# A change to a kernel

A Trainium2 kernel in raw Bass. Each change is traced through the code before it is run; then its result is given, and at the end why.

## The inputs

From the reference program:

~~~python
D_MODEL = 1024
BATCH = 1
SEQ = 1024
DEPTH = 1
SSM_WIDTH = D_MODEL // 2
SSM_GROUP = 16
SSM_GROUPS = SSM_WIDTH // SSM_GROUP
SSM_STATE = 64
SSM_CHUNK_MAX = 512
DT_MIN = 1e-3
DT_MAX = 1e-1
ATTN_HEADS = 8
HEAD_DIM = 64
ATTN_WIDTH = ATTN_HEADS * HEAD_DIM
IDX_HEADS = 8
IDX_DIM = 64
IDX_SCALE = (IDX_HEADS * IDX_DIM) ** -0.5
TOPK_MAX = 256
Q_BLOCK = 128
RMS_EPS = 1e-6
IN_WIDTHS = (
    SSM_WIDTH,
    SSM_WIDTH,
    ATTN_WIDTH,
    HEAD_DIM,
    HEAD_DIM,
    ATTN_WIDTH,
    IDX_HEADS * IDX_DIM,
    IDX_DIM,
    IDX_HEADS,
    D_MODEL,
    D_MODEL,
)
IN_COLS = sum(IN_WIDTHS)
IN_SPLITS = tuple(int(s) for s in np.cumsum(IN_WIDTHS)[:-1])
D_MIX = 2 * D_MODEL
D_ATT = D_MIX // 2
ATT_HEAD_DIM = 64
ATT_HEADS = D_ATT // ATT_HEAD_DIM
ATT_STEPS = 128
DILATIONS = (1, 4, 16)
D_SSM = D_MIX - D_ATT
SSM_HEAD_DIM = 64
SSM_HEADS = D_SSM // SSM_HEAD_DIM
SSM_GROUPS_2 = 2
SSM_STATE_2 = 128
CONV_WIDTH = 4
CHUNK = 128
NORM_EPS = 1e-5
def setup_inputs(seed=0):
    out = dict(first_inputs(seed))
    for name, value in second_inputs(seed + 1).items():
        if name != "x":
            out[name + "_2"] = value
    return out
def setup_inputs(seed=0):
    import zlib
    import numpy as np
    out = dict(_drawn_inputs(seed))
    spreads = {}
    factors = {'norm_g': 8.0,
     'b_mod': 8.0,
     'a_re': 64.0,
     'a_im': 64.0,
     'b_re': 64.0,
     'b_im': 64.0,
     'c_re': 64.0,
     'c_im': 64.0,
     'log_dt': 64.0,
     'b_glu': 50.274,
     'conv_b_2': 3.46,
     'ln_b_2': 2.676}
    for name, (base, spread) in spreads.items():
        noise = np.random.default_rng([zlib.crc32(name.encode()), seed]).standard_normal(out[name].shape)
        drawn = base * np.exp(spread * noise) if base else spread * noise
        out[name] = __import__('jax').numpy.asarray(drawn.astype(out[name].dtype))
    for name, factor in factors.items():
        out[name] = (out[name] * factor).astype(out[name].dtype)
    return out
~~~

## The kernel

This version passes the check below. Parts that the changes do not touch are left out, as marked.

~~~python
from contextlib import ExitStack
import numpy as np
import concourse.bass as bass
from concourse import mybir
F32 = mybir.dt.float32
BF16 = mybir.dt.bfloat16
ALU = mybir.AluOpType
ACT = mybir.ActivationFunctionType
AX_X = mybir.AxisListType.X
P = 128
SEQ = 1024
D = 1024
KD = D // P
NT = SEQ // P
LOADW = 4096
# ... lines 16 to 24 left out
TOPK = 256
IDX_SCALE = 512.0 ** -0.5
ATTN_SCALE = 0.125
RMS_EPS = 1e-6
NORM_EPS = 1e-5
HEADS2 = 16
RES = 4
RUN = P // RES
FAR = 7 * RUN
WINDOW = FAR + 2 * P
CHUNK = 128
CONV_TILES = 12
ALPHA = 2.0 ** 0.25
SLOPES = [2.0 ** (-8.0 * (h + 1) / HEADS2) for h in range(HEADS2)]
BIG = 1.0e30
CAUSAL_FILL = -1.0e37
TAKEN = -3.0e38
TAKEN_LIMIT = -2.0e38
ROUND = 1.5 * 2.0 ** 23
TWO_PI = 2.0 * np.pi
PI2_A = 6.28125
PI2_B = float(np.float32(0.0019350051879882812))
PI2_C = TWO_PI - PI2_A - PI2_B
SIN_SCALE = 6.2831845
HALF_PI = float(np.float32(np.pi / 2))
def prefix(sizes):
    at, out = 0, {}
    for name, n in sizes:
        out[name] = slice(at, at + n)
        at += n
    return out, at
PARAMS, NPARAM = prefix([
    ("c", 8), ("normg", 8), ("bshift", 8), ("bscale", 8),
    ("ar", 16), ("ai", 16), ("ldt", 16), ("br", 256), ("bi", 256), ("cr", 256), ("ci", 256),
    ("dskip", 16), ("bglu", 8),
    ("convw", 48), ("convb", 12), ("dtb", 16), ("alog", 16), ("dskip2", 16), ("attg", 8), ("ssmg", 8)])
EARLY_PARAMS = 32
CONSTS, NCONST = prefix([
    ("ident", 128), ("ones", 128), ("tri", 128), ("step", 256), ("ahead_fill", 128), ("ahead_big", 128)])
def weight_plan():
    loads = ["qi", "q", "xa", "za", "ga0", "ga1", "gb0", "glu",
             "zb", "ao", "gb1", "gate0", "gate1", "bo", "out0", "out1", "xbc0", "xbc1", "xbc2", "zs0", "zs1"]
# ... lines 67 to 72 stand in the diff
EARLY_PAIR = 4
BETWEEN_TURNS = {4 * n + 2 * share: (EARLY_PAIR + n, share) for n in range(4) for share in (FIRST_HALF, SECOND_HALF)}
CHANNELS = (8, 10, 0, 1, 2, 3, 9, 11, 4, 5, 6, 7)
TURNED = [p for p, ch in enumerate(CHANNELS) if ch < 10]
OUT_ORDER = [(f"out{c}", 4 * half + t) for half in range(2) for c in range(2) for t in range(4)]
FIRST_ORDER = [("small", 0), ("small", 2), ("qi", 0), ("qi", 2), ("small", 1), ("small", 3), ("small", 4), ("small", 5),
               ("qi", 1), ("qi", 3)]
SMALL_COLS = 216
NORM_PARTS = ((0, 2), (2, 4), (4, 8))
MOD_ORDER = (0, 2, 1, 3)
MOD_COLS = 128
WARM_PRODUCTS = 10
def unit_plan():
    count = {"small": 6, "glu": 16, "ao": 16, "bo": 16, "gate0": 1, "gate1": 1}
    for j in range(8):
        count[f"pair{j}"] = len(PAIR_UNITS)
    units, first = [], {}
    for name in ["small"] + LOADS:
        first[name] = len(units)
        units += [(name, i) for i in range(count.get(name, 8))]
    units[0:len(FIRST_ORDER)] = FIRST_ORDER
    a = first["out0"]
    units[a:a + 16] = OUT_ORDER
    a = first["xbc0"]
    units[a:a + 4] = [("xbc0", i) for i in (0, 2, 1, 3)]
    a = first["xbc1"]
    first = {name: u + 3 * (u >= a) for name, u in first.items()}
    first["dt"] = a
    units[a:a] = [("dt", i) for i in range(3)]
    a = first["xbc2"]
    first = {name: u + (u >= a) for name, u in first.items()}
    first["sums"] = a
    units[a:a] = [("sums", 0)]
    return units, first
UNITS, FIRST = unit_plan()
WHOLE = {"small", "qi", "q", "gate0", "gate1"}
SPLIT_LOADS = [n for n in LOADS if n not in WHOLE]
LOW, HIGH = 0, 1
PRODUCTS = ((LOW, HIGH), (HIGH, LOW), (HIGH, HIGH))
WIDE_BANKS = 4
SPILLED = ("ga0", "ga1", "gb0", "gb1")
BESIDE = ((2, 2, 4), (4, 1, 4), (4, 1, 4), (4, 1, 4))
# ... lines 115 to 118 left out
def beside(b, place):
    start = FIRST["xa"] + 2 + sum(sum(n) for n in BESIDE[:b]) + sum(BESIDE[b][:place])
    end = FIRST["glu"] if place == 3 else start + BESIDE[b][place]
    return range(start, end)
def unit_bank(u):
    if UNITS[u][0] in ("gb1", "gate0", "gate1"):
        return 0
    if UNITS[u][0] in ("q", "zs0", "zs1"):
        return u % 2
    if UNITS[u][0] == "xa":
        return UNITS[u][1] % WIDE_BANKS
    if UNITS[u][0][:4] == "pair":
        return UNITS[u][1] % 2 if UNITS[u][0] == "pair0" else 0
    return (u + 2) % WIDE_BANKS
def bank_before(u):
    for v in range(u - 1, -1, -1):
        if unit_bank(v) == unit_bank(u):
            return v
    return None
def layer_kernel(nc, x, mods, first_weights, loads, params, consts, rows, alibi, out, x2_dram, gates_dram, q_dram, sums_dram):
    ctx = ExitStack()
    with ctx:
        def sb(name, shape):
            return ctx.enter_context(nc.sbuf_tensor(name, shape, F32))
        def sem(name):
            return ctx.enter_context(nc.semaphore(name))
        W = sb("W", [P, 2, LOADW])
        hT = sb("hT", [P, KD, SEQ])
        arena = sb("arena", [P, 31744])
        pk = sb("pk", [P, NPARAM])
        ck = sb("ck", [P, NCONST])
        small = sb("small", [P, 2816])
        ps = ctx.enter_context(nc.psum_tensor("ps", [P, 8, BANK], F32))
        def area(a, n, pattern=None, **k):
            v = arena[:, a:a + n]
            return v.rearrange(pattern, **k) if pattern else v
        def par(name):
            return pk[:, PARAMS[name]]
        def con(name):
            return ck[:, CONSTS[name]]
        cursor = [0]
        def parts(v):
            b = v.bitcast(BF16)
            names = "abc"[:len(v.shape) - 2]
            lead = " ".join(names)
            return b.rearrange(f"p {lead} (n two) -> p {lead} n two", two=2)
        def low(v):
            b = parts(v)
            return b[:, :, LOW] if len(v.shape) == 2 else b[:, :, :, LOW]
# ... lines 168 to 173 stand in the diff
            v = small[:, cursor[0]:cursor[0] + n]
            cursor[0] += n
            return v.rearrange(pattern, **k) if pattern else v
        ident, tri, ones = con("ident"), con("tri"), con("ones")
        mod_sum = [[area(28672 + 768 * m + 384 * c, 384) for c in range(2)] for m in range(4)]
        csil_wide = area(15872, KD * MOD_COLS, "p (k n) -> p k n", k=KD)
        still = area(16896, 512)
        small_w = area(26944, KD * SMALL_COLS, "p (k n) -> p k n", k=KD)
        square_junk = [area(24064 + 512 * t, 512).bitcast(BF16) for t in range(4)]
        XR0 = area(0, 8192, "p (t d) -> p t d", t=NT)
        h_whole = [area(11776 + 1024 * k, 1024) for k in range(4)] + [area(19968 + 1024 * k, 1024) for k in range(4)]
        SC = area(0, 4608)
        qiT = area(4608, 4096, "p (f t) -> p f t", f=4)
        yaT = qiT
        qT1 = qiT
        gbT = area(0, 8192, "p (f t) -> p f t", f=KD)
        kiT = area(8704, 1024)
        vwT = area(25920, 1024)
        kT1 = area(9728, 1024)
        vw = area(10752, 1024, "p (t c) -> p t c", t=NT)
        U = area(11776, 4096, "p (g c) -> p g c", g=PAIRS)
        mT = area(11776, 8192, "p (f t) -> p f t", f=KD)
        zaT = area(19968, 4096, "p (f t) -> p f t", f=4)
        flags = area(30208, 1024)
        running = area(8704, 1024)
        q_stage = [area(27136 + 512 * s, 512) for s in range(2)]
        stage = [area(8704, 512), area(9216, 512), area(31232, 512)]
        zbT = area(24064, 4096, "p (f t) -> p f t", f=4)
        ybT = zbT
        relu_sl = [area(24064 + 1024 * s, 1024) for s in range(2)]
        tmp = [area(28160 + 512 * s, 512) for s in range(4)]
        XR = area(0, 8192, "p (t d) -> p t d", t=NT)
        gate = area(8704, 1024)
        frow = area(9728, 1024)
        bgate = area(19968, 1024)
        x2_junk = [area(20992 + 1024 * s, 1024) for s in range(2)]
        BH = area(15872, 1024, "p (r g s q) -> p r g s q", r=2, g=BATCH_PAIRS, s=SUB)
        CE = area(16896, 2048, "p (r g s q) -> p r g s q", r=2, g=BATCH_PAIRS, s=8)
        BT = area(18944, 1024, "p (r g m) -> p r g m", r=2, g=BATCH_PAIRS)
        TP = area(24064, 512, "p (g m) -> p g m", g=BATCH_PAIRS)
        cosT = area(24576, 1024)
        sinT = area(25600, 1024)
# ... lines 216 to 279 left out
        s_w = [sem(f"weights_loaded{i}") for i in range(2)]
# ... lines 281 to 343 left out
        s_spill = [sem(f"gate_stored{i}") for i in range(3)]
        s_qst = [sem(f"query_stored{i}") for i in range(2)]
        s_qback = sem("queries_back")
        s_back = [sem(f"{n}_gate_back") for n in ("first", "second")]
        s_ht2 = sem("second_hT_written")
        s_dtv = sem("dt_vector")
        s_dtw = sem("dt_weights_kept")
        s_dta = sem("dt_scalar")
        s_conv = sem("channels_convolved")
        s_silu = sem("channels_activated")
        s_ct = sem("channels_transposed")
        s_xs = sem("channels_placed")
        s_sums = sem("decay_sums_stored")
        s_rows = [sem(f"decay_rows_loaded{i}") for i in range(2)]
        s_cume = sem("decay_sums_copied")
        s_csb = sem("chunk_scores_made")
        s_cbm = sem("chunk_scores_masked")
        s_rel = sem("decay_differences_made")
        s_xg = sem("scaled_inputs_ready")
        s_dec = sem("decays_ready")
        s_mt = sem("masked_products_ready")
        s_yd = sem("chunk_outputs_made")
        s_yo = sem("chunk_outputs_read")
        s_gated = sem("chunks_gated")
        s_nrm = {n: [sem(f"{n}_{w}") for w in names] for n, names in
                 (("ssm", ("squares", "mean", "root", "inverse", "transposed", "placed")),
                  ("att", ("squares", "mean", "root", "inverse")))}
        s_alibi = sem("alibi_loaded")
        s_ln = [sem(f"layernorm_{w}") for w in ("var", "root", "row")]
        s_out = sem("output_stored")
        s_att = [{w: sem(f"att1_{w}") for w in ("scores", "biased", "exp", "inverse", "scaled", "transposed",
                                                "weighted", "read")},
                 {w: sem(f"att2_{w}") for w in ("scores", "biased", "exp", "inverse", "scaled", "transposed", "copied",
                                                "weighted", "read")}]
        s_att[0]["copied"] = [sem(f"att1_copied{x}") for x in range(2)]
        block = ctx.enter_context(nc.Block())
        def unit_end(name):
            return max(u for u, (load, _) in enumerate(UNITS) if load == name) + 1
        def conv_ready(ct):
            i = {0: 2, 1: 3}.get(ct, 2 * (ct % 4) + 1)
            return FIRST[f"xbc{ct // 4}"] + i + 1
        def turns_of(p):
# ... lines 386 to 395 stand in the diff
            q = u - FIRST["ga0"]
            return q % 2, q // 2
        def sc_at(i):
            return SC[:, 64 * i * (i + 1):64 * i * (i + 1) + P * (i + 1)]
        def turned(n):
            return n % KD, n // KD
        def mod_weights(m):
            return W[:, m, :] if m < 2 else hT[:, 4 * m - 8:4 * m - 4, :].rearrange("p k t -> p (k t)")
        items1 = [(i, j, i, j) for i in range(NT) for j in range(HEADS1 // 2)]
        items2 = [(j, i, i, j) for j in range(HEADS2 // 2) for i in range(NT)]
        def pair_gate(j):
            return mixA[:, j, :] if j else y2_sum
        def groups_of(items):
            g, out_ = 0, []
            for it in items:
                blocks, mine = it[2] + 1, []
                for b in range(0, blocks, 4):
                    mine.append((g, b, min(4, blocks - b)))
                    g += 1
                out_.append(mine)
            return out_
        groups1 = groups_of(items1)
        def products(groups, m):
            return groups[m][-1][0] + 1
        def far_keys(i):
            return RUN * i if i >= 2 else 0
        def far_turned(i):
            return RUN * (i - i % 2) if i >= 2 else 0
        def window(i):
            return far_keys(i) + P * min(i + 1, 2)
        def near_place(i, back):
            return (i + 1 + back) % 2
        V_TURNS = {0: (0, "far"), 1: (0, "near")}
        for j in range(1, 8):
            V_TURNS[8 * j - 2], V_TURNS[8 * j - 1] = (j, "far"), (j, "near")
        item_group, v_group, groups_made = {}, {}, []
        count = 0
        for n in range(len(items2) + 2):
            if 1 <= n <= len(items2):
                item_group[n - 1] = count
                count += 1
            if n in V_TURNS:
                v_group[n] = count
                count += 1
            groups_made.append(count)
        FREE_BANK = 6
        def apart(i, b0, x):
            return i >= FREE_BANK and b0 > 0 and x == 0
        def turned_bank(i, b0, x):
            return 0 if apart(i, b0, x) else 6 + x
        @block.sync
        def _(sp):
            def load(n):
                if LOADS[n] in ("gate1", "bo"):
                    sp.wait_ge(s_gsum, 1 if LOADS[n] == "gate1" else 2)
                elif LOADS[n] == "out0":
                    sp.wait_ge(s_unit, unit_end("gb1"))
                elif n >= 2:
# ... lines 454 to 460 stand in the diff
                    sp.wait_ge(s_dec, m - 1)
                row = sums_dram[16 * c + 8 * g:16 * c + 8 * g + 8, :].rearrange("h l -> (h l)").unsqueeze(0).to_broadcast([P, 1024])
                nc.sync.dma_start(sums_rows[m % 2].rearrange("p h l -> p (h l)"), row).then_inc(s_rows[m % 2], 16)
            nc.sync.dma_start(pk[:, 0:EARLY_PARAMS], params[:, 0:EARLY_PARAMS]).then_inc(s_par, 16)
            def tokens(part):
                t0, t1 = NORM_PARTS[part]
                nc.sync.dma_start(XR0[:, t0:t1, :], x[t0 * P:t1 * P].rearrange("(t p) d -> p t d", p=P))\
                    .then_inc(s_x[part], 16)
            tokens(0)
            tokens(1)
            nc.sync.dma_start(ck[:, 0:256], consts[:, 0:256]).then_inc(s_con, 16)
            for m in MOD_ORDER[:2]:
                nc.sync.dma_start(mod_weights(m), mods[m]).then_inc(s_modw[m], 16)
            nc.sync.dma_start(small_w, first_weights.rearrange("p (k n) -> p k n", k=KD)).then_inc(s_smallw, 16)
            for m in MOD_ORDER[2:]:
                nc.sync.dma_start(mod_weights(m), mods[m]).then_inc(s_modw[m], 16)
            tokens(2)
            load(0)
            nc.sync.dma_start(pk[:, EARLY_PARAMS:], params[:, EARLY_PARAMS:]).then_inc(s_par2, 16)
            nc.sync.dma_start(ck[:, 256:], consts[:, 256:]).then_inc(s_con2, 16)
            for n in range(1, len(LOADS)):
                if LOADS[n] not in ("gate1", "bo", "out0"):
                    load(n)
                name = LOADS[n - 1]
                if name == "xbc2":
                    sp.wait_ge(s_cume, 1)
                    nc.sync.dma_start(sums_dram, sumsT).then_inc(s_sums, 16)
                    sp.wait_ge(s_sums, 16)
                    sums_row(0)
                    sums_row(1)
                if name == "zs0":
                    for m in range(2, 7):
                        sums_row(m)
                if name == "zs1":
                    for m in range(7, 16):
                        sums_row(m)
                if name == "q":
                    for i in range(8):
                        sp.wait_ge(s_free, FIRST["q"] + i + 1)
                        at_ = (i // 2) * SEQ + (i % 2) * 512
                        nc.sync.dma_start(q_dram[:, at_:at_ + 512], q_stage[i % 2]).then_inc(s_qst[i % 2], 16)
                if name == "zb":
                    for slot in range(2):
                        sp.wait_ge(s_qst[slot], 16 * 4)
                    nc.sync.dma_start(qT1.rearrange("p f t -> p (f t)"), q_dram).then_inc(s_qback, 16)
                if name in SPILLED:
                    for u in range(FIRST[name], unit_end(name)):
                        slot, _ = spill_slot(u)
                        at_ = (4 * int(name[2]) + UNITS[u][1] // 2) * SEQ + (UNITS[u][1] % 2) * 512
                        sp.wait_ge(s_free, u + 1)
                        nc.sync.dma_start(gates_dram[int(name[1] == "b"), :, at_:at_ + 512], stage[slot])\
                            .then_inc(s_spill[slot], 16)
                        if u == FIRST["gb1"] + 5:
                            load(LOADS.index("gate1"))
                    if name == "gb1":
                        load(LOADS.index("bo"))
                        load(LOADS.index("out0"))
            for t in range(NT):
                sp.wait_ge(s_ln[2], t + 1)
                nc.sync.dma_start(out[t * P:(t + 1) * P, :], res[:, t, :]).then_inc(s_out, 16)
            sp.wait_ge(s_out, 16 * NT)
        @block.gpsimd
        def _(pool):
            chain = [0]
            def link(ins):
                chain[0] += 1
                ins.then_inc(s_g, 1)
                pool.wait_ge(s_g, chain[0])
            def mult(o, a, b):
                return nc.gpsimd.tensor_tensor(o, a, b, ALU.mult)
# ... lines 531 to 540 stand in the diff
            pool.wait_ge(s_prv, 3)
            pool.wait_ge(s_par2, 16)
            pool.wait_ge(s_con2, 16)
            link(nc.gpsimd.memset(CE[:], 0.0))
            def output_blocks(b):
                gs = slice(BATCH_PAIRS * b, BATCH_PAIRS * (b + 1))
                cr = par("cr").rearrange("p (g q) -> p g q", g=PAIRS)[:, gs, :]
                ci = par("ci").rearrange("p (g q) -> p g q", g=PAIRS)[:, gs, :]
                if b:
                    pool.wait_ge(s_yps, b)
                for first, n in ((0, 3), (3, 2)):
                    t1, t2 = (area(31240 + 192 * w, 64 * n, "p (k g q) -> p k g q", k=n, g=BATCH_PAIRS) for w in range(2))
                    shape = [P, n, BATCH_PAIRS, PG]
                    er = pw[:, 0, first:first + n, gs].unsqueeze(3).to_broadcast(shape)
                    ei = pw[:, 1, first:first + n, gs].unsqueeze(3).to_broadcast(shape)
                    cr_, ci_ = (v.unsqueeze(1).to_broadcast(shape) for v in (cr, ci))
                    def place(r, half):
                        rows_, cols = slice(64 * half, 64 * half + 64), slice(PG * half, PG * half + PG)
                        dst = CE[rows_, r, :, 3 + first:3 + first + n, cols].rearrange("p g k q -> p k g q")
                        return nc.gpsimd.tensor_tensor(dst, t1[rows_], t2[rows_], ALU.subtract)
                    mult(t1, cr_, er)
                    link(mult(t2, ci_, ei))
                    for half in range(2):
                        last = place(0, half)
                    link(last)
                    mult(t1, cr_, ei)
                    link(mult(t2, ci_, er))
                    link(nc.gpsimd.tensor_scalar(t1, t1, -1.0, None, ALU.mult))
                    for half in range(2):
                        last = place(1, half)
                        if first:
                            last.then_inc(s_bhg, 1)
                        elif half:
                            link(last)
                pool.wait_ge(s_bhg, 2 * (b + 1))
            def turns(b):
                gs = slice(BATCH_PAIRS * b, BATCH_PAIRS * (b + 1))
                pool.wait_ge(*((s_hout, b) if b else (s_ixa, 6 * HEADS1)))
                turn = cosT.rearrange("p (g c) -> p g c", g=BATCH_PAIRS)
                link(mult(turn, con("step").unsqueeze(1).to_broadcast([P, BATCH_PAIRS, NCH]),
                          frac[:, gs].unsqueeze(2).to_broadcast([P, BATCH_PAIRS, NCH])))
                link(nc.gpsimd.tensor_scalar(sinT, cosT, ROUND, None, ALU.add))
                link(nc.gpsimd.tensor_scalar(sinT, sinT, ROUND, None, ALU.subtract))
                nc.gpsimd.tensor_tensor(sinT, cosT, sinT, ALU.subtract).then_inc(s_turn, 1)
                pool.wait_ge(s_turn, b + 1)
            def gelu_low(b):
                pool.wait_ge(s_ya, b + 1)
                v = yaT[:, b, :]
                nc.gpsimd.tensor_tensor(low(v), v, high(v), ALU.subtract).then_inc(s_yalow, 1)
# ... lines 590 to 608 left out
            for c in range(8):
# ... lines 610 to 615 left out
                nc.gpsimd.tensor_tensor(low(za), za, high(za), ALU.subtract).then_inc(s_comb, 1)
# ... lines 617 to 626 left out
            def gated_low(m):
# ... lines 628 to 630 left out
                nc.gpsimd.tensor_tensor(low(v), v, high(v), ALU.subtract).then_inc(s_yblow, 1)
# ... lines 632 to 639 left out
            for slot, times in enumerate((12, 12, 8)):
# ... lines 641 to 672 left out
            for name in ("xbc1", "xbc2", "zs0", "zs1"):
                split(name)
            split("pair0")
            split("woS0")
            split("woS1")
            split("pair1")
            def pair_done(j):
                if j:
                    pool.wait_ge(s_ysq, j + 1)
                    nc.gpsimd.tensor_tensor(y2_sum, y2_sum, pair_y, ALU.add).then_inc(s_yacc, 1)
                else:
                    pool.wait_ge(s_ysq, 1)
                for half in range(2):
                    pool.wait_ge(s_yg, 2 * j + half + 1)
                    v = mixA[:, j, half * 512:half * 512 + 512]
                    nc.gpsimd.tensor_tensor(low(v), v, high(v), ALU.subtract).then_inc(s_alow, 1)
                if j:
                    pool.wait_ge(s_yacc, j)
                pool.wait_ge(s_alow, 2 * j + 2)
            for j in range(8):
                if j >= 1:
                    pair_done(j - 1)
                if j == 7:
                    pool.wait_ge(s_unit, unit_end("pair7"))
                    pool.wait_ge(s_x2st, 16 * NT)
                    nc.gpsimd.dma_start(hT[:], x2_dram.rearrange("t p d -> p t d")).then_inc(s_xr, 16)
                split(f"pair{j + 2}" if j < 6 else f"woA{j - 6}")
            pair_done(7)
            pool.wait_ge(s_att[1]["weighted"], 32)
            nc.gpsimd.dma_start(lng, rows[2]).then_inc(s_row, 16)
            nc.gpsimd.dma_start(lnb, rows[3]).then_inc(s_row, 16)
            pool.wait_ge(s_xr, 32)
            for t in range(NT):
                nc.gpsimd.tensor_tensor(res[:, t, :], res[:, t, :], hT[:, t, :], ALU.add).then_inc(s_xadd, 1)
                pool.wait_ge(s_xadd, t + 1)
        @block.tensor
        def _(pe):
            mm = nc.tensor.matmul
            def operands(name, i):
                whole = name in WHOLE
                w = W[:, LOADS.index(name) % 2, :] if name in LOADS else None
# ... lines 714 to 719 stand in the diff
                    if whole:
                        return h_whole[k][:, t0:t0 + n]
                    return h_parts(k, t0, n) if tile is hT else parts(tile[:, k, t0:t0 + n])
                half = (i % 2) * 512
                full = slice(0, 512)
                if name == "dt":
                    return KD, [(full, lambda k: parts(dt_weights[:, k, :]), lambda k: acts(hT, k, half, 512))]
                if name[:4] == "gate":
                    return 1, [(full, lambda k: ones, lambda k: gate[:, 512 * int(name[4]):512 * int(name[4]) + 512])]
                if name == "small" and i < 2:
                    return KD, [(full, lambda k: weights(KD, k, P, 72), lambda k: acts(hT, k, half, 512))]
                if name == "small":
                    return KD, [(full, lambda k: weights(KD, k, 0, P), lambda k: acts(hT, k, half, 512))]
                if name == "glu":
                    c0 = (i % 2) * 512 + (i // 4) * P
                    h0 = ((i // 2) % 2) * 512
                    return 4, [(full, lambda k: weights(4, k, c0, P), lambda k: acts(yaT, k, h0, 512))]
                if name == "ao":
                    return 4, [(full, lambda k: weights(4, k, (i // 2) * P, P), lambda k: acts(zaT, k, half, 512))]
                if name == "bo":
                    h0 = (i // 8) * 512
                    return 4, [(full, lambda k: weights(4, k, (i % 8) * P, P), lambda k: acts(ybT, k, h0, 512))]
                if name in ("out0", "out1", "zs0", "zs1"):
                    src = mT if name[0] == "o" else hT
                    return KD, [(full, lambda k: acts(src, k, i * P, P), lambda k: weights(KD, k, 0, 512))]
                if name[:4] == "pair":
                    what, h = PAIR_UNITS[i]
                    c0 = P * "qkvz".index(what)
                    return KD, [(full, lambda k: weights(KD, k, c0, P), lambda k: acts(hT, k, h * 512, 512))]
                if name[:2] == "wo":
                    src = mixS if name[2] == "S" else mixA
                    return KD, [(full, lambda k: acts(src, k, i * P, P), lambda k: weights(KD, k, 0, 512))]
                return KD, [(full, lambda k: weights(KD, k, (i // 2) * P, P), lambda k: acts(hT, k, half, 512))]
            def unit(u, share=None):
                name, i = UNITS[u]
                n = LOADS.index(name) if name in LOADS else None
                whole = name in WHOLE
                if name[:4] == "gate":
                    pe.wait_ge(s_gsum, int(name[4]) + 1)
                elif (name, i) == ("small", 0) and share != 1:
                    pe.wait_ge(s_smallw, 16)
                elif (name, i) == ("dt", 0):
                    pe.wait_ge(s_dtw, 1)
                elif name in LOADS and i == 0 and share != 1:
                    if whole:
                        pe.wait_ge(s_w[n % 2], loads_done(n))
# ... lines 766 to 793 left out
                steps, pieces = operands(name, i)
                some = range(steps)
                if share is not None and len(pieces) == 1:
                    some = some[:steps // 2] if share == 0 else some[steps // 2:]
                elif share is not None:
                    pieces = pieces[:len(pieces) // 2] if share == 0 else pieces[len(pieces) // 2:]
                spans = [(piece, some) for piece in pieces]
                for (cols, lhs, rhs), span in spans:
                    for k in span:
# ... lines 803 to 806 left out
                        if whole:
                            last = mm(o, left, right, start=(k == 0), stop=(k == steps - 1))
                            continue
                        for a, b in PRODUCTS:
                            last = mm(o, left[:, :, a], right[:, :, b], start=(k == 0 and (a, b) == PRODUCTS[0]),
                                      stop=(k == steps - 1 and (a, b) == PRODUCTS[-1]))
# ... lines 813 to 817 left out
            def turn_tiles(src, rows_made, made, read, between):
                for n in range(16):
# ... lines 820 to 827 left out
                    last.then_inc(made, 1)
                    between(n)
            halves = (slice(0, DH), slice(DH, P))
            def pair_attention(sems, items, groups, q_of, k_of, v_of, tiles, filler):
# ... lines 832 to 843 left out
                for n in range(len(items) + 1):
# ... lines 845 to 858 left out
                    if n >= 1:
                        m = n - 1
                        for g, b0, nb in groups[m]:
# ... lines 862 to 874 left out
                            pending.append((m, g, b0, nb))
# ... lines 876 to 1030 left out
            for i in range(2, NT):
                for j in range(HEADS1 // 2):
# ... lines 1033 to 1035 left out
                    for a in range(0, keys, BANK):
                        e = min(a + BANK, keys)
                        for x, rows_ in enumerate((slice(0, 64), slice(64, 128))):
# ... lines 1039 to 1106 left out
            units("gate1")
# ... lines 1108 to 1163 left out
            ahead = FIRST["zs0"]
# ... lines 1165 to 1200 left out
            units("woS0")
            units("woS1")
# ... lines 1203 to 1207 left out
            pe.wait_ge(s_free, unit_end("woS1"))
            window_attention(s_att[1], items2, next_pair)
            pe.wait_ge(s_att[1]["read"], 32)
            wo = FIRST["woA0"]
# ... lines 1212 to 1224 left out
        def _(act):
            A = nc.scalar.activation
            chain = [0]
            def link(ins):
                chain[0] += 1
                ins.then_inc(s_a, 1)
                act.wait_ge(s_a, chain[0])
            def evac(u):
# ... lines 1233 to 1238 left out
                elif name == "small" and i < 4:
                    for tile, rows_ in ((kT1, slice(0, 64)), (kiT, slice(64, 128))):
                        for to in (slice(0, 64), slice(64, 128)):
                            last = A(tile[to, half], bank[rows_], ACT.Copy)
# ... lines 1243 to 1296 left out
                elif name in ("zs0", "zs1"):
# ... lines 1298 to 1312 left out
                elif name[:3] == "woS":
                    if name == "woS0" and i == 0:
# ... lines 1315 to 1396 left out
            for k in range(KD):
                A(h_parts(k, 0, SEQ)[:, :, HIGH], h_whole[k], ACT.Copy).then_inc(s_hhigh, 1)
# ... lines 1399 to 1447 left out
            evacs("gate1")
# ... lines 1449 to 1457 left out
            def x2_high(some):
                for n in some:
                    act.wait_ge(s_xt2, n + 1)
                    k, half = turned(n)
                    A(h_parts(k, half * 512, 512)[:, :, HIGH], ps[:, 4 + n % 4, :], ACT.Copy).then_inc(s_h2, 1)
# ... lines 1463 to 1476 left out
            def steps():
# ... lines 1478 to 1490 left out
            for ct in range(CONV_TILES):
                if ct == 4:
                    steps()
# ... lines 1494 to 1519 left out
            evac(FIRST["zs0"])
# ... lines 1521 to 1523 left out
            evac(FIRST["zs0"] + 1)
            differences(2)
            evac(FIRST["zs0"] + AHEAD)
# ... lines 1527 to 1533 left out
            for m in range(16):
# ... lines 1535 to 1540 left out
                if m + 1 < 16:
                    evac(FIRST["zs0"] + AHEAD + m + 1)
            for u in range(FIRST["zs0"] + AHEAD + 16, FIRST["pair0"] + EARLY_PAIR):
# ... lines 1544 to 1550 left out
            for n in range(16):
                act.wait_ge(s_nrm["ssm"][4], n + 1)
                k, half = turned(n)
                A(high(mixS[:, k, half * 512:half * 512 + 512]), ps[:, 4 + n % 4, :], ACT.Copy,
                  scale=par("ssmg")[:, k:k + 1]).then_inc(s_mixh, 1)
                between_turns(n)
            evacs("woS0")
            evacs("woS1")
# ... lines 1559 to 1574 left out
        def _(dve):
            chain = [0]
            V = nc.vector
            def link(ins):
                chain[0] += 1
                ins.then_inc(s_v, 1)
                dve.wait_ge(s_v, chain[0])
            def mult(o, a, b):
                return V.tensor_tensor(o, a, b, ALU.mult)
            def pair_attention(sems, items, groups, tiles, bias_of, close, between):
# ... lines 1585 to 1595 left out
                for n in range(len(items) + 1):
# ... lines 1597 to 1611 left out
                    if n < len(items):
                        dve.wait_ge(sems["exp"], 2 * n + 2)
                        two = slice((n % 2) * 2, (n % 2) * 2 + 2)
                        V.reciprocal(rden[:, two], den[:, two]).then_inc(sems["inverse"], 1)
# ... lines 1616 to 1619 left out
            def window_attention(sems, items, bias_of, close, extra):
                def copies(m):
                    i, g = items[m][2], item_group[m]
                    for x in range(2):
# ... lines 1624 to 1626 left out
                        to = at2["cols"][:, m % 2, x]
                        far = far_turned(i)
                        if far % P == 0:
                            cols = slice(0 if i else P, 2 * P + far)
                            V.tensor_copy(to[:, cols], ps[:, 6 + x, cols]).then_inc(sems["copied"], 1)
                        else:
                            whole = 2 * P + far - far % P
                            V.tensor_copy(to[:, 0:whole], ps[:, 6 + x, 0:whole])
                            V.tensor_copy(to[0:far % P, whole:whole + P], ps[0:far % P, 6 + x, whole:whole + P])\
# ... lines 1636 to 1646 left out
                for n in range(len(items) + 2):
# ... lines 1648 to 1662 left out
                    if n < len(items):
                        dve.wait_ge(sems["exp"], 2 * n + 2)
                        two = slice((n % 2) * 2, (n % 2) * 2 + 2)
                        V.reciprocal(rden[:, two], den[:, two]).then_inc(sems["inverse"], 1)
# ... lines 1667 to 1697 left out
            def scale_shift(q):
                cols = slice(4 * q, 4 * q + 4)
                dve.wait_ge(s_mcol, 2 * q + 2)
                made = [ps[:, r, :].rearrange("p (c n) -> p c n", n=MOD_COLS)[:, :, 0] for r in range(2)]
                V.tensor_tensor(shf[:, cols], made[0], par("bshift")[:, cols], ALU.add)
                link(V.tensor_tensor(sc1[:, cols], made[1], par("bscale")[:, cols], ALU.add))
# ... lines 1704 to 1721 left out
            V.tensor_tensor(low(dt_weights), dt_weights, high(dt_weights), ALU.subtract).then_inc(s_dtw, 1)
# ... lines 1723 to 1729 left out
            link(V.tensor_scalar(kk, kk, ROUND, None, ALU.subtract))
# ... lines 1731 to 1736 left out
            link(V.tensor_scalar(kk, kk, ROUND, None, ALU.subtract))
            V.tensor_tensor(frac, frac, kk, ALU.subtract)
# ... lines 1739 to 1745 left out
            for k, (a, b) in ((2, (1, 1)), (3, (2, 1)), (4, (2, 2))):
# ... lines 1747 to 1750 left out
                V.tensor_tensor(pw[:, 0, k, :], r1, r2, ALU.subtract)
# ... lines 1752 to 1758 left out
            link(V.tensor_scalar(kk, pw[:, 0, 1, :], 1.0, None, ALU.subtract))
# ... lines 1760 to 1764 left out
            link(V.tensor_tensor(th, th, aid, ALU.subtract))
# ... lines 1766 to 1775 left out
            link(V.tensor_tensor(bb[:, 0], t256[:, 0], t256[:, 1], ALU.subtract))
# ... lines 1777 to 1784 left out
            for k in range(KD):
                dve.wait_ge(s_hhigh, k + 1)
                v = h_parts(k, 0, SEQ)
                V.tensor_tensor(v[:, :, LOW], h_whole[k], v[:, :, HIGH], ALU.subtract).then_inc(s_hlow, 1)
# ... lines 1789 to 1798 left out
            def counts(levels):
                made = []
                for b, i in enumerate(COUNTED):
                    if b >= 2:
                        dve.wait_ge(s_v, made[b - 2])
# ... lines 1804 to 1806 left out
                    made.append(chain[0])
                dve.wait_ge(s_v, chain[0])
            def prepare_counts():
# ... lines 1810 to 1812 left out
                for b, i in enumerate(COUNTED):
# ... lines 1814 to 1817 left out
                for b, i in enumerate(COUNTED):
# ... lines 1819 to 1849 left out
            for b in range(4):
# ... lines 1851 to 1857 left out
                for r in range(2):
                    mult(t1, b_[r], er)
                    link(mult(t2, b_[1 - r], ei))
                    for half in range(2):
                        rows_, cols = slice(64 * half, 64 * half + 64), slice(PG * half, PG * half + PG)
                        last = V.tensor_tensor(BH[rows_, r, :, :, cols], t1[rows_], t2[rows_], ALU.add if r else ALU.subtract)
# ... lines 1864 to 1884 left out
                link(V.tensor_tensor(gi, by_pair(rot_a), by_pair(rot_b), ALU.subtract))
# ... lines 1886 to 1895 left out
                V.tensor_tensor(gr, by_pair(rot_a), by_pair(rot_b), ALU.subtract).then_inc(s_hout, 1)
# ... lines 1897 to 1914 left out
            for b, i in enumerate(COUNTED):
                n = P * (i + 1)
                s_, f_, c_ = sc_at(i), flags[:, 0:n], running[:, 0:n]
                link(V.tensor_scalar(s_, s_, digits4[:, b:b + 1], sign4[:, b:b + 1], ALU.subtract, ALU.mult))
# ... lines 1919 to 1934 left out
            def split_out(name, pieces=(0, 8)):
                n = LOADS.index(name)
                dve.wait_ge(s_w[n % 2], loads_done(n))
                w = W[:, n % 2, 512 * pieces[0]:512 * pieces[1]]
                if pieces[1] == 8:
                    dve.wait_ge(s_pack, SPLIT_LOADS.index(name))
                last = V.tensor_tensor(low(w), w, high(w), ALU.subtract)
                if pieces[1] == 8:
                    last.then_inc(s_pack, 1)
            def gate_sums(item):
# ... lines 1945 to 1949 left out
                n = LOADS.index(f"gate{r}")
                v = gate[:, 512 * r:512 * r + 512]
                w = W[:, half_of(n), :].rearrange("p (k n) -> p k n", k=KD)[:, k, :]
                if k == 0:
                    dve.wait_ge(s_w[half_of(n)], loads_done(n))
# ... lines 1955 to 1962 left out
            for i in range(16):
                dve.wait_ge(s_comb, 25 + i)
                m = mT[:, i % 8, (i // 8) * 512:(i // 8) * 512 + 512]
                V.tensor_tensor(low(m), m, high(m), ALU.subtract).then_inc(s_mlow, 1)
                if 11 <= i < 15:
                    split_out("out1", (2 * i - 22, 2 * i - 20))
            dve.wait_ge(s_free, unit_end("gate1"))
# ... lines 1970 to 1981 left out
            def x2_low(some):
                for n in some:
# ... lines 1984 to 1986 left out
                    V.tensor_tensor(v[:, :, LOW], ps[:, 4 + n % 4, :], v[:, :, HIGH], ALU.subtract).then_inc(s_ht2, 1)
# ... lines 1988 to 1997 left out
            def steps():
# ... lines 1999 to 2013 left out
            for ct in range(CONV_TILES):
                if ct == 4:
                    steps()
                if ct == 8:
                    dve.wait_ge(s_cume, 1)
                    V.tensor_tensor(dte, dte, cst, ALU.subtract).then_inc(s_dtv, 1)
# ... lines 2020 to 2064 left out
            for m in range(16):
# ... lines 2066 to 2091 left out
                dve.wait_ge(s_free, FIRST["zs0"] + m + 1)
# ... lines 2093 to 2108 left out
            for n in range(16):
# ... lines 2110 to 2112 left out
                V.scalar_tensor_tensor(low(v), ps[:, 4 + n % 4, :], par("ssmg")[:, k:k + 1], high(v),
                                       ALU.mult, ALU.subtract).then_inc(s_nrm["ssm"][5], 1)
# ... lines 2115 to 2148 left out
            def row_norm(t):
# ... lines 2150 to 2152 left out
                V.scalar_tensor_tensor(row, row, mean, lng, ALU.subtract, ALU.mult)
# ... lines 2154 to 2156 left out
            for u in range(FIRST["woA0"], len(UNITS)):
# ... lines 2158 to 2165 left out
                if u == FIRST["woA0"]:
# ... lines 2167 to 2169 left out
def arrange(inputs):
# ... lines 2171 to 2177 left out
    at = {}
    pos = 0
    for name, n in (("xa", 512), ("za", 512), ("q", 512), ("k", 64), ("v", 64), ("zb", 512), ("qi", 512), ("ki", 64),
                    ("wi", 8), ("ga", 1024), ("gb", 1024)):
        at[name] = w_in[:, pos:pos + n]
        pos += n
    q2, k2, v2, z2, zs2, xbc2, dt2 = np.split(w_in2, np.cumsum([1024, 1024, 1024, 1024, 1024, 1536]), axis=1)
    made = {
        "small": np.concatenate([at["k"], at["ki"], at["v"], at["wi"], dt2], axis=1),
        "qi": at["qi"], "xa": at["xa"], "za": at["za"], "q": at["q"], "zb": at["zb"],
        "glu": a["w_glu"][0], "ao": a["w_a_o"][0], "bo": a["w_b_o"][0]}
    for n in range(6):
        made[f"mod{n}" if n < 4 else f"gate{n - 4}"] = a["w_mod"][0][:, 512 * n:512 * n + 512]
    for n in range(2):
        cols = slice(512 * n, 512 * n + 512)
        made[f"ga{n}"], made[f"gb{n}"] = at["ga"][:, cols], at["gb"][:, cols]
        made[f"out{n}"], made[f"zs{n}"] = a["w_out"][0][:, cols], zs2[:, cols]
    order = np.concatenate([np.arange(P * ch, P * ch + P) for ch in CHANNELS])
    for n in range(3):
        made[f"xbc{n}"] = xbc2[:, order[512 * n:512 * n + 512]]
    for j in range(8):
        cols = slice(128 * j, 128 * j + 128)
        made[f"pair{j}"] = np.concatenate([q2[:, cols], k2[:, cols], v2[:, cols], z2[:, cols]], axis=1)
    for j in range(2):
        cols = slice(512 * j, 512 * j + 512)
        made[f"woA{j}"], made[f"woS{j}"] = a["w_out_2"][0][:1024, cols], a["w_out_2"][0][1024:, cols]
    loads = np.stack([tiles(made[n]) for n in LOADS])
    mods = np.stack([tiles(made[f"mod{n}"]) for n in range(4)])
    first_weights = made["small"].reshape(KD, P, SMALL_COLS).transpose(1, 0, 2).reshape(P, KD * SMALL_COLS)
# ... lines 2207 to 2238 left out
    for name, v in (("ident", np.eye(P)), ("tri", r[:, None] <= r[None, :]), ("ones", 1.0),
                    ("step", np.arange(NCH)[None, :]), ("ahead_fill", ahead * CAUSAL_FILL), ("ahead_big", ahead * BIG)):
        consts[:, CONSTS[name]] = v
# ... lines 2242 to 2244 left out
    times = sum(((d >= 0) & (d % n == 0) & (d <= 128 * n)).astype(np.float64) for n in (1, 4, 16))
    alibi = np.stack([d, np.where(times > 0, -np.log(np.maximum(times, 1)), BIG)]).astype(np.float32)
    return {"x": a["x"][0], "mods": mods, "first_weights": first_weights, "loads": loads, "params": params, "consts": consts, "rows": rows, "alibi": alibi}
def kernel(**inputs):
# ... lines 2249 to 2254 left out
    for name, v in arrange(inputs).items():
        v = _np.ascontiguousarray(v)
        arrays[f"in_{name}"] = v
        args.append(nc.dram_tensor(f"in_{name}", v.shape, _mybir.dt.float32, kind="ExternalInput").ap())
# ... lines 2259 to 2266 left out
~~~

## The check

Each version is built for the chip and then run in the instruction-level simulator with its race detector on. The run must end, and the outputs must be finite and agree with the reference within bounds. A version can fail by a data race, a semaphore race, a deadlock, NaN or inf, wrong values, a read of memory that it has not written, or a refusal by the build. The simulator fills memory that was never written with NaN and refuses most reads of bytes that still belong to an earlier tile.

## Change 1, to the kernel above

~~~diff
--- before.py
+++ after.py
@@ -67,6 +67,30 @@
     loads += ["pair0", "woS0", "woS1"] + [f"pair{j}" for j in range(1, 8)] + ["woA0", "woA1"]
     return loads
 LOADS = weight_plan()
+PLANAR = ("zs0", "zs1", "woS0", "woS1", "woA0", "woA1")
+SPARE_CHUNK = 16
+def half_of(n):
+    return (n + (LOADS[n] == "gate1")) % 2
+def chunk_plan():
+    slots, hole = [list(range(8)), list(range(8, 16))], SPARE_CHUNK
+    loaded, made = {}, {}
+    for n, name in enumerate(LOADS):
+        h = half_of(n)
+        loaded[name] = made[name] = sorted(slots[h])
+        if name in PLANAR:
+            made[name] = [hole] + loaded[name][:7]
+            hole = loaded[name][7]
+        slots[h] = made[name]
+    return loaded, made
+LOADED_AT, MADE_AT = chunk_plan()
+def chunk_runs(name):
+    at, runs = LOADED_AT[name], []
+    for k in range(8):
+        if k and at[k] == at[k - 1] + 1 and at[k] != SPARE_CHUNK:
+            runs[-1][1] += 1
+        else:
+            runs.append([k, 1])
+    return runs
 PAIR_UNITS = (("q", 0), ("q", 1), ("k", 0), ("k", 1), ("v", 0), ("v", 1), ("z", 0), ("z", 1))
 FIRST_HALF, SECOND_HALF = 0, 1
 AHEAD = 2
@@ -168,6 +192,8 @@
         def high(v):
             b = parts(v)
             return b[:, :, HIGH] if len(v.shape) == 2 else b[:, :, :, HIGH]
+        def planes(v):
+            return v.bitcast(BF16).rearrange("p (two t) -> p t two", two=2)
         def h_parts(k, t0, n):
             return hT[:, k, :].bitcast(BF16).rearrange("p (two t) -> p t two", two=2)[:, t0:t0 + n, :]
         def little(n, pattern=None, **k):
@@ -386,10 +412,12 @@
             return sum(q <= p for q in TURNED)
         def chunk_of(m):
             return m % NT, m // NT
-        def half_of(n):
-            return (n + (LOADS[n] == "gate1")) % 2
         def loads_done(n):
-            return 16 * sum(half_of(m) == half_of(n) for m in range(n + 1))
+            return 16 * sum(len(chunk_runs(LOADS[m])) for m in range(n + 1) if half_of(m) == half_of(n))
+        def chunks(at, n):
+            if at == SPARE_CHUNK:
+                return ck[:, CONSTS["step"].start:CONSTS["step"].start + 512]
+            return W[:].rearrange("p a b -> p (a b)")[:, 512 * at:512 * (at + n)]
         def spill_slot(u):
             if UNITS[u][0] == "gb1":
                 return 2, u - FIRST["gb1"]
@@ -454,7 +482,9 @@
                     sp.wait_ge(s_unit, unit_end(LOADS[n - 2]))
                 else:
                     sp.wait_ge(s_mcol, MOD_ORDER.index(n) + 1)
-                nc.sync.dma_start(W[:, half_of(n), :], loads[n]).then_inc(s_w[half_of(n)], 16)
+                for k, run in chunk_runs(LOADS[n]):
+                    nc.sync.dma_start(chunks(LOADED_AT[LOADS[n]][k], run), loads[n][:, 512 * k:512 * (k + run)])\
+                        .then_inc(s_w[half_of(n)], 16)
             def sums_row(m):
                 c, g = chunk_of(m)
                 if m >= 2:
@@ -531,10 +561,16 @@
             def split(name, pieces=(0, 8)):
                 n = LOADS.index(name)
                 pool.wait_ge(s_w[n % 2], loads_done(n))
-                w = W[:, n % 2, :]
-                for a in range(512 * pieces[0], 512 * pieces[1], 512):
-                    v = w[:, a:a + 512]
-                    last = nc.gpsimd.tensor_tensor(low(v), v, high(v), ALU.subtract)
+                for k in range(*pieces):
+                    v = chunks(LOADED_AT[name][k], 1)
+                    if name in PLANAR:
+                        to = planes(chunks(MADE_AT[name][k], 1))
+                        nc.gpsimd.tensor_copy(to[:, :, HIGH], high(v))
+                        last = nc.gpsimd.tensor_tensor(to[:, :, LOW], v, high(v), ALU.subtract)
+                        if k < 7:
+                            link(last)
+                    else:
+                        last = nc.gpsimd.tensor_tensor(low(v), v, high(v), ALU.subtract)
                 if pieces[1] == 8:
                     last.then_inc(s_pack, 1)
                     pool.wait_ge(s_pack, SPLIT_LOADS.index(name) + 1)
@@ -714,6 +750,11 @@
                 def weights(steps, k, c0, n):
                     if name == "small":
                         return small_w[:, k, c0:c0 + n]
+                    if name in PLANAR:
+                        return planes(chunks(MADE_AT[name][k], 1))
+                    if steps == KD and name in MADE_AT:
+                        v = chunks(MADE_AT[name][k], 1)[:, c0:c0 + n]
+                        return v if whole else parts(v)
                     v = w.rearrange("p (k n) -> p k n", k=steps)[:, k, c0:c0 + n]
                     return v if whole else parts(v)
                 def acts(tile, k, t0, n):
~~~

### Trace

1. Hunks in diff order.
   - Module level: adds `PLANAR`, `SPARE_CHUNK = 16`, a module `half_of`, and `chunk_plan` giving `LOADED_AT`/`MADE_AT`, which are lists of 512-column chunk places (0..7 in W half 0, 8..15 in half 1, 16 outside W). `chunk_runs` groups them into DMAs.
   - `planes(v)`: a bf16 view with the low plane first and the high plane second.
   - The local `half_of` goes, `loads_done` counts 16 per run, and `chunks(at, n)` maps a place to W or to `ck`.
   - `load(n)`: one DMA per run, on `s_w[half]`.
   - Pool `split`: planar names are moved to the made places, with `link` on `s_g`.
   - PE `weights`: planar view, or the made chunk when `steps == KD`.

2. Indices of `LOADS`: qi 0, q 1, xa 2, za 3, ga0 4, ga1 5, gb0 6, glu 7, zb 8, ao 9, gb1 10, gate0 11, gate1 12, bo 13, out0 14, out1 15, xbc0..2 16..18, zs0 19, zs1 20, pair0 21, woS0 22, woS1 23, pair1..pair7 24..30, woA0 31, woA1 32. Only gate1 departs from `n % 2`, as before.

3. `chunk_plan` run by hand. Up to xbc2, places are 0..7 or 8..15 in order.
   - zs0: loaded 8..15, made [16, 8..14], hole 15.
   - zs1: loaded 0..7, made [15, 0..6], hole 7.
   - pair0: loaded and made [8..14, 16].
   - woS0: loaded [0..6, 15], made [7, 0..6], hole 15.
   - woS1: loaded [8..14, 16], made [15, 8..14], hole 16.
   - pair1: 0..7. pair2: 8..15. Later pairs alternate the same.
   - woA0: loaded 8..15, made [16, 8..14], hole 15.
   - woA1: loaded 0..7, made [15, 0..6].

4. Is place 16 in bounds? `CONSTS` has ident 0..127, ones 128..255, tri 256..383, step 384..639, ahead_fill 640..767, ahead_big 768..895. The slice is 384:896, and NCONST is 896. It fits exactly and leaves ident, ones and tri alone.

5. Are step, ahead_fill or ahead_big still wanted when place 16 is first overwritten? The first write is the zs0 split. The printed reader of step is `turns(b)` on the same Pool stream, earlier and linked. No printed line reads the two masks; by name and fill value they belong to the first layer's causal scores. The zs0 split waits for load 19, which follows `s_unit >= unit_end("xbc1")`, and PE reaches those units after the first attention. The second layer's visible mask sources are `tri` and `alibi`. Readers in left-out lines cannot be checked. The constant DMA `ck[:, 256:]` was itself waited on by Pool with `s_con2, 16`.

6. Can a load overwrite chunks that PE still reads? Load n takes exactly the sorted made places of the previous load in its half.
   - pair0 (21) writes 8..14 and 16, the places of zs0's made form, after `unit_end("zs0")`.
   - woS0 (22) writes 0..6 and 15 after `unit_end("zs1")`, and zs1's made places were 15, 0..6.
   - woS1 (23) waits on pair0, pair1 (24) on woS0, pair2 (25) on woS1 (15, 8..14).
   - At the end woA0 waits on pair6 and woA1 on pair7.
   The wait `sp.wait_ge(s_unit, unit_end(LOADS[n - 2]))` covers each.

7. Who last touched the hole when a split writes its chunk 0? For zs1 it is 15, whose last reader is zs0's k = 7 copy on Pool; PE reads only 16, 8..14 for zs0. That split ends with `pool.wait_ge(s_pack, ...)`. For woS0 it is 7, emptied by zs1's k = 7. For woS1 it is 15, emptied by woS0's k = 7; zs1's use of 15 by PE ended before woS0 was even loaded. For woA0 it is 16, emptied by woS1. For woA1 it is 15, emptied by woA0. No live reader is found.

8. Inside a planar split, first trip for zs0: k = 0 reads 8, writes 16, links. k = 1 reads 9, writes 8. k = 7 reads 15, writes 14. The write of place 8 at k = 1 must follow both reads at k = 0, but only the `tensor_tensor` is linked. The `tensor_copy` precedes it on the Pool queue, which the Trainium skill calls strict FIFO, per core on this engine. The Pool warning concerns partitions written by another core; here every operation keeps its own partitions, so each core finishes its copy before its subtraction, and the semaphore needs all cores. The same idiom stands in `mult(t1, cr_, er)` with `link(mult(t2, ci_, ei))`. Seven links, and the eighth carries `s_pack`: `if k < 7` prevents a double update.

9. Do the two writes form right values? `to[:, :, HIGH]` is the copy of the upper bf16, exact. `to[:, :, LOW]` is v minus that value, the same arithmetic as before. Source and destination never coincide, since `made[k]` is `loaded[k-1]`. Operands are SBUF with bf16 at even addresses, legal on Pool, and counts agree at 512.

10. PE side. Planar names use `weights(KD, k, 0, 512)` only, so ignoring c0 and n is harmless. The result is [P, 512, 2], and `right[:, :, b]` has unit step and 512 columns. Other eight-step names in `LOADS` take `chunks(MADE_AT[name][k], 1)[:, c0:c0 + n]`; pair0 with k = 7 then reads place 16, where Pool split it in place through `LOADED_AT`.

11. DMA counting. `chunk_runs("pair0")` is [0,7],[7,1]; woS0 and woS1 likewise; all others give one run. After pair0, `s_w[1]` must reach 32 + 16 times the earlier loads of that half, and `loads_done(21)` sums exactly that. Could one partial DMA fill another's count? The wait is for the full total of all started DMAs in that half, and load n + 2 starts only after the units of n. The two DMAs write disjoint places. `loads[n][:, 3584:4096]` is in bounds of 4096.

12. DVE `split_out` keeps `W[:, n % 2, ...]`; its printed caller handles out1, which is unrotated. `half_of` remains reachable for `gate_sums`. The extra `s_g` increments go through `chain`; no printed line of another engine waits on `s_g`. No added wait depends on later work, so no cycle arises: the new waits are on Pool's own finished instructions.

13. Weighing: rotation, loads, holes, counts and views agree. The riskiest new access is the zs0 split writing over `ck` columns 384..895. It is closed for printed readers by Pool order and by the wait behind load 19; a mask reader in an omitted second-layer line is the residual risk. Forecast: the version should pass.

Verdict before the run: it passes the check (chance of passing: 88 in 100).

### Result

The version passed the check. It also gave the right result on a Trainium2 chip.

## Why change 1 passed

A near version failed with a data race:

~~~text
RaceCondition: Single-core race (core 0)
WRITE(W) without proper synchronization with prior op READ(W) which is Pool instruction #355, but this WRITE is only synchronized with Pool instructions through #353.
Prior Instruction I-966 :  PL TensorTensor out=[dt.bfloat16@ck_set+768:[[1792, 128], [1, 512]]] in=[dt.float32@W_set+4096:[[8192, 128], [1, 512]], dt.bfloat16@W_set+8193:[[16384, 128], [2, 512]]] op=AluOpType.subtract 
Current Instruction I-967 :  PL TensorCopy out=[dt.bfloat16@W_set+8704:[[16384, 128], [1, 512]]] in=[dt.bfloat16@W_set+9217:[[16384, 128], [2, 512]]] 
~~~

From that version to this one:

~~~diff
--- before.py
+++ after.py
@@ -568,4 +568,6 @@
                         nc.gpsimd.tensor_copy(to[:, :, HIGH], high(v))
                         last = nc.gpsimd.tensor_tensor(to[:, :, LOW], v, high(v), ALU.subtract)
+                        if k < 7:
+                            link(last)
                     else:
                         last = nc.gpsimd.tensor_tensor(low(v), v, high(v), ALU.subtract)
~~~

The riskiest place is the planar `split` on Pool, where each chunk after the first is written over the place its predecessor was just read from. For zs0, `LOADED_AT` is 8..15 and `MADE_AT` is [16, 8..14]. At k = 0 the subtraction reads place 8 and writes place 16. At k = 1 `nc.gpsimd.tensor_copy(to[:, :, HIGH], high(v))` writes place 8.

The near version's message names this pair. I-966 writes `ck_set+768` (float32 column 384, place 16) and reads `W_set+4096` as float32 and 8193 as bf16 (place 8). I-967 writes bf16 8704, the high plane of place 8, and reads 9217, in place 9. The read is Pool instruction #355, but the write was synchronized only through #353.

The two added lines, `if k < 7:` and `link(last)`, increment `s_g` on the subtraction and make Pool wait for it before the next chunk. The last chunk instead carries `s_pack`, followed by `pool.wait_ge(s_pack, ...)`. The rule comes from the message: Pool program order alone does not order such a read and write. A semaphore wait or an explicit drain must. Linking only the second of the two instructions satisfied the detector.

The near version was not run on a chip; this version gave the right result there.

The trace in hindsight. The forecast was right. Step 8 decided it, with the right pair, place 8 read at k = 0 and written at k = 1.

False details:
- Step 7, "whose last reader is zs0's k = 7 copy": the last reader of place 15 is the k = 7 `tensor_tensor`, issued after the copy and covered by `s_pack`.
- Step 9, "since `made[k]` is `loaded[k-1]`": this fails at k = 0, where the destination is the hole.
- Step 11, "load n + 2 starts only after the units of n": out0 (14) waits for gb1's units, not those of gate1 (12), and gate1 and bo wait on `s_gsum`.

None changes the outcome. Step 5 rested partly on left-out lines and the masks' names; the pass and the chip's right result settle that doubt for this version.

To carry over. When an in-place transform on Pool becomes one that shifts each chunk into the place just vacated, check that a semaphore wait or an explicit drain separates the last read of a place from the next chunk's write to it, including across calls.
